# A change to a kernel

A Trainium2 kernel in Tile. Each change is traced through the code before it is run; then its result is given, and at the end why.

## The inputs

From the reference program:

~~~python
D_MODEL = 1024
BATCH = 1
SEQ = 256
DEPTH = 2
MEM_LEN = 256
RMS_EPS = 1e-6
ROPE_THETA = 500000.0
ROPE_FRACTION = 4
Q_BLOCK = 128
MOBA_HEADS = 6
MOBA_DIM = 64
MOBA_BLOCK = 256
MOBA_TOPK = 3
MOBA_Q_BLOCK = 64
DIFF_HEADS = 4
DIFF_QK_DIM = 32
DIFF_V_DIM = 64
SB_HEADS = 6
SB_DIM = 64
XATTN_HEADS = 4
XATTN_DIM = 128
MOBA_W = MOBA_HEADS * MOBA_DIM
DIFF_QK_W = DIFF_HEADS * 2 * DIFF_QK_DIM
DIFF_W = DIFF_HEADS * DIFF_V_DIM
SB_W = SB_HEADS * SB_DIM
D_MIX = MOBA_W + DIFF_W + SB_W
IN_SPLIT_SIZES = (MOBA_W, MOBA_W, MOBA_W, MOBA_W,
                  DIFF_QK_W, DIFF_QK_W, DIFF_W, DIFF_W,
                  SB_W, SB_W, SB_W, SB_W)
D_IN = 4 * MOBA_W + 2 * DIFF_QK_W + 2 * DIFF_W + 4 * SB_W
XATTN_W = XATTN_HEADS * XATTN_DIM
CHUNK = 64
N_META = 16
META_PAD = CHUNK - N_META
HEAD_DIM = 64
A_HEADS = 8
IDX_HEADS = 8
IDX_DIM = 64
DSA_MAX_K = 256
A_QBLK = 64
B_HEADS = 8
B_VDIM = 2 * HEAD_DIM
C_HEADS = 8
C_KV_HEADS = 2
C_WINDOW = 128
D_WIDTH = 512
D_FF = 2816
def setup_inputs(seed=0):
    out = dict(first_inputs(seed))
    for name, value in second_inputs(seed + 1).items():
        if name != "x":
            out[name + "_2"] = value
    return out
def setup_inputs(seed=0):
    import zlib
    import numpy as np
    out = dict(_drawn_inputs(seed))
    spreads = {}
    factors = {'diff_lambda_q1': 5.412,
     'diff_head_norm_g': 3.951,
     'xattn_norm_g': 7.955,
     'mem_norm_g': 5.571,
     'ev_a_q_norm_2': 8.0,
     'ev_a_k_norm_2': 8.0,
     'od_c_q_norm_2': 8.0,
     'od_c_k_norm_2': 8.0,
     'od_c_sinks_2': 8.0,
     'od_d_scale_2': 3.012}
    for name, (base, spread) in spreads.items():
        noise = np.random.default_rng([zlib.crc32(name.encode()), seed]).standard_normal(out[name].shape)
        drawn = base * np.exp(spread * noise) if base else spread * noise
        out[name] = __import__('jax').numpy.asarray(drawn.astype(out[name].dtype))
    for name, factor in factors.items():
        out[name] = (out[name] * factor).astype(out[name].dtype)
    return out
~~~

## The kernel

This version passes the check below. Parts that the changes do not touch are left out, as marked.

~~~python
import math
from contextlib import ExitStack
import numpy as np
import concourse.bass as bass
import concourse.tile as tile
from concourse import mybir
from concourse._compat import with_exitstack
F32 = mybir.dt.float32
F32R = mybir.dt.float32r
BF16 = mybir.dt.bfloat16
I32 = mybir.dt.int32
AF = mybir.ActivationFunctionType
OP = mybir.AluOpType
AX = mybir.AxisListType
PSUM = bass.MemoryType.PSUM
P = 128
# ... lines 17 to 19 left out
T1 = 256
META = 16
# ... lines 22 to 27 left out
INV64 = [1.0, 0.193922758102417, 0.03760603070259094, 0.00729266507551074,
         0.001414213445968926, 0.00027424818836152554, 5.3182957344688475e-05,
         1.0313385246263351e-05]
INV32 = [1.0, 0.03760603070259094, 0.001414213445968926, 5.3182957344688475e-05]
# ... lines 32 to 43 left out
TWO_PI = 6.28125, 0.0019350051879882812, 3.019916050561733e-07
TURN = 12582912.0
G_ATTN, G_XATTN, G_MEM, G_FINAL, G_FFN1, G_MIX, G_FFN2, G_DSCALE, G_HEADS = (
    0, 16, 32, 48, 56, 72, 88, 104, 108)
G_ROWS = 114
def shape_constants():
    cols, at, n, part = [], {}, 0, []
    def put(name, a):
        nonlocal n
        a = np.asarray(a, np.float32)
        full = np.zeros((P, a.shape[1]), np.float32)
        full[: a.shape[0]] = a
        at[name] = (n, a.shape[1])
        cols.append(full)
        n += a.shape[1]
# ... lines 59 to 82 stand in the diff
    part.append(n)
    t = np.arange(T2)
    ang = t[None, :].astype(np.float32) * np.asarray(INVR, np.float32)[p % 32][:, None]
    put("rcos", np.cos(ang.astype(np.float64)))
    put("rsin", np.sin(ang.astype(np.float64)))
    chunk = (t + 48) // 64
    adm, win = [], []
    for q0, nq, nk, _ in SEGS:
        qc, kc = chunk[q0 : q0 + nq, None], chunk[None, :nk]
        adm.append(np.where(kc <= qc, 0.0, NEG))
        win.append(np.where((t[None, :nk] < META) | ((kc <= qc) & (kc >= qc - 2)), 0.0, NEG))
    adm, win = np.concatenate(adm, 1), np.concatenate(win, 1)
    put("adm", adm)
    put("adm2", 2 * adm + NEG)
    put("win", win)
    gam = np.log(1.0 - 2.0 ** (-5.0 - np.arange(8)))
# ... lines 99 to 105 stand in the diff
        self.name, self.kt, self.step, self.tokens, self.ncols = name, kt, step, tokens, ncols
        kk = min(8, 2048 // step)
        self.groups = []
        for g in range(0, ncols, step):
            n = min(step, ncols - g)
            self.groups.append((g, n, [(w, k0, min(kk, kt - k0), c0 + g, n) for k0 in range(0, kt, kk)]))
class Norm:
    def __init__(self, m, t, g0, t0=0):
        self.m, self.t, self.g0, self.t0 = m, t, g0, t0
        self.xs = [None] * KD
        self.acc = self.row = self.col = None
    def add(self, k, h):
# ... lines 118 to 121 left out
    def square(self, h, k):
# ... lines 123 to 125 left out
        if self.acc is None:
# ... lines 127 to 129 left out
        if k == KD - 1:
            m.spawn(self.stats(), 2)
            m.hold = lambda: self.row is not None
    def stats(self):
        m, nc, t = self.m, self.m.nc, self.t
        tk = m.toks(t)
        ps = m.pt()
        for i, t0 in enumerate(tk):
            nc.tensor.matmul(ps[:, i : i + 1], self.acc[:, t0 : t0 + P], m.c("ones")[:, :1], start=True, stop=True)
        self.col = m.mean_rsqrt(ps, len(tk), D, keep=True)
        yield 2
        self.row = m.spread(self.col, t)
class Model:
    def __init__(self, ctx, tc, io, out, probe=None):
        self.tc, self.nc, self.io, self.out = tc, tc.nc, io, out
        self.probe = probe or (lambda name, ap: None)
        pool = lambda name, **k: ctx.enter_context(tc.tile_pool(name=name, bufs=1, **k))
        self.cp, self.wp, self.ap, self.pp = pool("c"), pool("w"), pool("a"), pool("p", space=PSUM)
        self.now, self.tasks, self.lanes, self.evacs, self.lates, self.hold = 0, [], [], [], [], None
        self.plan = self.make_plan()
# ... lines 150 to 155 stand in the diff
    def lane(self, gens, width, stagger):
        self.lanes.append([list(gens), width, stagger, [], -99])
    def late(self, fn):
        self.lates.append(fn)
    @staticmethod
    def step(task, now):
        try:
            task[0] = now + (next(task[1]) or 1)
            return True
        except StopIteration:
            return False
    def tick(self):
        self.now += 1
        lates, self.lates = self.lates, []
        if self.hold is not None:
            self.run_tasks()
        if self.hold is None or self.hold():
# ... lines 173 to 179 left out
        for lane in self.lanes:
            gens, width, stagger, active, last = lane
            lane[3] = active = [t for t in active if t[0] > self.now or self.step(t, self.now)]
            if gens and len(active) < width and self.now >= last + stagger:
                task = [self.now, gens.pop(0)]
                lane[4] = self.now
                if self.step(task, self.now):
                    active.append(task)
# ... lines 188 to 193 left out
    def until(self, cond):
        for _ in range(400):
# ... lines 196 to 199 left out
    def fm(self, t=T2, dt=F32):
        return self.ap.tile([P, t], dt, tag="fm", name="fm", bufs=FM_BUFS)
    def vt(self, n=512):
        return self.ap.tile([P, n], F32, tag="vt", name="vt", bufs=VT_BUFS)
    def wide(self):
        halves = self.vt(), self.vt()
        return lambda c0, n: halves[c0 // 512][:, c0 % 512 : c0 % 512 + n]
    def small(self, n=48, dt=F32):
        return self.ap.tile([P, n], dt, tag="small", name="small", bufs=SMALL_BUFS)
    def kept(self, n=24):
        return self.ap.tile([P, n], F32, tag="kept", name="kept", bufs=8)
    def keep(self, n, name, dt=F32):
        return self.cp.tile([P, n], dt, name=name)
    def ps(self, tag, bufs):
        return self.pp.tile([P, 512], F32, tag=tag, name=tag, bufs=bufs)
    def pm(self):
        return self.ps("pm", 3)
    def pa(self):
        return self.ps("pa", 2)
    def pt(self):
        return self.ps("pt", 2)
    def po(self):
        return self.ps("po", 1)
    def c(self, name, rows=P):
        c0, n = AT[name]
        return self.const[:rows, c0 : c0 + n]
    def gain(self, i):
        return self.gains[:, i : i + 1]
    def make_plan(self):
        io, plan = self.io, []
        def put(*a, **k):
            plan.append(Proj(*a, **k))
        for l in range(DEPTH):
            w, kv = io["w_in"][l], io["w_xkv"]
            put("mqk", w, 0, 768, KD)
            put("mv", w, 768, 384, KD, 384, True)
            put("dv", w, 2048, 256, KD, 256, True)
            put("dqk", w, 1536, 512, KD)
            put("sv", w, 3328, 384, KD, 384, True)
            put("sqk", w, 2560, 768, KD)
            put("mg", w, 1152, 384, KD)
            put("dg", w, 2304, 256, KD)
            put("sg", w, 3712, 384, KD)
            if l == 0:
                put("memk", kv[0], 0, 512, KD)
# ... lines 245 to 261 left out
        for name, c0, n in (("ik", 2048, 72), ("iq", 1536, 512), ("av", 1024, 512), ("aqk", 0, 1024),
                            ("bv", 3144, 1024), ("bqk", 2120, 1024), ("bg", 4168, 1024)):
            put(name, w, c0, n, KD)
        put("ev", io["ev_w_out_2"][0], 0, D, 12)
        ffn(0, 2)
        ffn(1, 1)
        w = io["od_w_in_2"][0]
        for name, c0, n in (("ckv", 512, 256), ("cq", 0, 512), ("dx", 768, 512)):
            put(name, w, c0, n, KD)
        put("od", io["od_w_out_2"][0], 0, D, KD)
        ffn(1, 2)
        return plan
    def load_weights(self, pieces=1):
        w, k0, nk, c0, n = self.chunks[len(self.raws)]
        raw = self.wp.tile([P, 2048], F32, tag="raw", name="raw", bufs=3)[:, : nk * n].rearrange("p (k c) -> p k c", k=nk)
        for k in range(0, nk, nk // pieces):
            part = slice(k, k + nk // pieces)
            self.nc.sync.dma_start(raw[:, part], w[(k0 + k) * P : (k0 + part.stop) * P, c0 : c0 + n].rearrange("(k p) c -> p k c", p=P))
        self.raws.append(raw)
    def feed_weights(self, count):
        nc = self.nc
        for _ in range(count):
            i = len(self.parts)
            if self.parts and self.parts[-1][2] is not None:
# ... lines 286 to 289 left out
            if i == len(self.parts):
                while len(self.raws) <= min(i, len(self.chunks) - 1):
# ... lines 292 to 295 left out
                half = slice(0, nk // 2)
                self.parts.append([hi, lo, nk // 2])
            else:
                hi, lo, at = self.parts[i]
                half = slice(at, nk)
                self.parts[i][2] = None
            raw = self.raws[i][:, half]
            nc.scalar.activation(hi[:, half], raw, AF.Copy)
            low = lambda: nc.vector.tensor_sub(lo[:, half], raw, hi[:, half].bitcast(F32))
            if half.start:
# ... lines 306 to 312 left out
    def use_weights(self):
        i = self.used
        self.until(lambda: len(self.parts) > i and self.parts[i][2] is None and not self.lates or len(self.parts) > i + 1)
        return self.parts[i][:2]
    def split(self, x, t, into, at, scalar=None, now=False):
        nc = self.nc
        hi, lo = self.fm(t, F32R), self.fm(t, F32R)
        if scalar is None:
            nc.scalar.activation(hi, x, AF.Copy)
        else:
            nc.scalar.activation(hi, x, AF.Copy, scale=scalar)
        def low():
            if scalar is None:
                nc.vector.tensor_sub(lo, x, hi.bitcast(F32))
            else:
                nc.vector.scalar_tensor_tensor(lo, x, scalar, hi.bitcast(F32), op0=OP.mult, op1=OP.subtract)
            into[at] = (hi, lo)
        low() if now else self.late(low)
    def project(self, name, xs, evac, t=T2, t0=0):
        nc = self.nc
        job = next(self.plan)
        assert job.name == name, (job.name, name)
        for g, n, chunks in job.groups:
            outs = [(m, min(P, n - m)) for m in range(0, n, P)] if not job.tokens else [(0, P), (P, P)]
            pss = [self.pm() for _ in outs]
            for _, k0, nk, _, _ in chunks:
                hi, lo = self.use_weights()
                for i, ((m, mc), ps) in enumerate(zip(outs, pss)):
                    for half in (range(0, (nk + 1) // 2), range((nk + 1) // 2, nk)):
                        for k in half:
                            self.until(lambda: xs[k0 + k] is not None)
                            xh, xl = xs[k0 + k]
                            for j in range(3):
                                if job.tokens:
                                    a = (xh, xh, xl)[j][:, m : m + P]
                                    b = (hi, lo, hi)[j][:, k]
                                    o = ps[:, :n]
                                else:
# ... lines 351 to 358 stand in the diff
                            if k0 + nk == job.kt:
                                if job.tokens:
                                    self.evacs.append(lambda i=i, ps=ps: evac(i, g, n, ps))
                                else:
                                    self.evacs.append(lambda m=m, mc=mc, ps=ps: evac((g + m) // P, mc, ps))
                        self.tick()
    def newton(self, v, y, a):
        nc = self.nc
        nc.vector.tensor_single_scalar(y.bitcast(I32), v.bitcast(I32), 1, op=OP.logical_shift_right)
        nc.vector.tensor_scalar(y.bitcast(I32), y.bitcast(I32), -1.0, float(0x5F3759DF), op0=OP.mult, op1=OP.add)
        for _ in range(3):
            nc.vector.scalar_tensor_tensor(a, y, -0.5, y, op0=OP.mult, op1=OP.mult)
            nc.vector.tensor_mul(a, a, v)
            nc.vector.scalar_tensor_tensor(y, a, 1.5, y, op0=OP.add, op1=OP.mult)
    def rsqrt(self, v, n, keep=False):
        y = self.kept()[:, :n] if keep else self.small()[:, :n]
        self.newton(v, y, self.small()[:, :n])
# ... lines 376 to 378 left out
    def mean_rsqrt(self, ps, n, dim, keep=False):
        v = self.small()[:, :n]
        self.nc.vector.tensor_scalar(v, ps[:, :n], 1.0 / dim, EPS, op0=OP.mult, op1=OP.add)
        return self.rsqrt(v, n, keep)
    def spread(self, col, t):
        nc = self.nc
        ps = self.pt()
        for i, t0 in enumerate(self.toks(t)):
            nc.tensor.transpose(ps[:, t0 : t0 + P], col[:, i : i + 1].to_broadcast([P, P]), self.c("ident"))
        row = self.fm(t)
        nc.scalar.activation(row, ps[:, :t], AF.Copy)
        return row
    def head_factors(self, tiles, t, per, got):
        nc = self.nc
        sqs = []
        for x in tiles:
            sq = self.fm(t)
            nc.scalar.activation(sq, x, AF.Square)
            sqs.append(sq)
        yield 1
        ps = self.pt()
        n, nh = 32 * len(tiles), 2 * len(tiles)
        for j, sq in enumerate(sqs):
            nc.tensor.matmul(ps[32 * j : 32 * j + 32, :t], self.c("sums" if per == 2 else "ones"), sq, start=True, stop=True)
        x = self.fm(t)
        nc.scalar.activation(x[:n], ps[:n, :t], AF.Copy)
        yield 1
        ps = self.pt()
        tk = self.toks(t)
        for i, t0 in enumerate(tk):
            self.transposed(x[:n, t0 : t0 + P], n, ps[:, i * P : i * P + n])
        v = self.small()[:, : nh * len(tk)]
        nc.vector.tensor_scalar(
            v.rearrange("p (i h) -> p i h", h=nh),
            ps[:, : len(tk) * P].rearrange("p (i h r) -> p i h r", r=16, h=8)[:, :, :nh, 0],
            per / P, EPS, op0=OP.mult, op1=OP.add)
        col = self.rsqrt(v, nh * len(tk))
        yield 2
        ps = self.pt()
        for i, t0 in enumerate(tk):
            self.transposed(col[:, i * nh : (i + 1) * nh], P, ps[:nh, t0 : t0 + P])
        hi, lo = self.fm(t, F32R)[:nh], self.fm(t, F32R)[:nh]
        nc.scalar.activation(hi, ps[:nh, :t], AF.Copy)
        nc.vector.tensor_sub(lo, ps[:nh, :t], hi.bitcast(F32))
        yield 2
        for j in range(len(tiles)):
            ps = self.pt()
            sel = self.headsel[:nh, j * P : (j + 1) * P]
# ... lines 427 to 431 left out
    def exps(self, ps, segs, scale, init=None):
        nc = self.nc
        out, m, s = self.vt(), self.small(4), self.small(4)
        for i, (c0, n, mask) in enumerate(segs):
            o = out[:, c0 : c0 + n]
            nc.vector.tensor_tensor_reduce(
                o, ps[:, c0 : c0 + n], mask, scale=-scale, scalar=3e38 if init is None else init,
                op0=OP.add, op1=OP.min, accum_out=m[:, i : i + 1])
            nc.scalar.activation(o, o, AF.Exp, scale=-1.0, bias=m[:, i : i + 1], accum_out=s[:, i : i + 1])
        return out, m, s
    def over(self, out, segs, s):
        nc = self.nc
        r = self.small(4)
        nc.vector.reciprocal(r[:, : len(segs)], s[:, : len(segs)])
        for i, (c0, n, _) in enumerate(segs):
            o = out[:, c0 : c0 + n]
            nc.vector.tensor_scalar_mul(o, o, r[:, i : i + 1])
    def causal_scores(self, q, k, ps, strict=False):
# ... lines 450 to 454 left out
    def causal_flip(self, p):
        nc = self.nc
        pt = self.pt()
        for i in range(3):
            nc.tensor.transpose(pt[:, i * P : (i + 1) * P], p[:, i * P : (i + 1) * P], self.c("ident"))
        pts = self.vt()
        nc.scalar.activation(pts[:, :384], pt[:, :384], AF.Copy)
        return pts
    def causal_pair(self, pts, v, c0, got):
        nc = self.nc
        po = self.po()
        for i, p in enumerate(pts):
            nc.tensor.matmul(po[64 * i : 64 * i + 64, :T1], v[0][:, c0 + 64 * i : c0 + 64 * i + 64], p[:, :T1], start=True, stop=False)
        for i, p in enumerate(pts):
            nc.tensor.matmul(po[64 * i : 64 * i + 64, P:T1], v[1][:, c0 + 64 * i : c0 + 64 * i + 64], p[:, T1 : T1 + P], start=False, stop=True)
        got(po[:, :T1])
    def causal_segs(self):
        cm = self.c("causal")
        return (0, P, cm[:, P:]), (P, T1, cm)
    def scalar_copy(self, out, x):
        self.nc.scalar.activation(out, x, AF.Copy)
    def transposed(self, src, rows, dst):
        self.nc.tensor.transpose(dst, src, self.c("ident")[:rows, :rows])
    def setup(self):
        nc, io = self.nc, self.io
        self.const = self.keep(CONST.shape[1], "const")
        cut = [0, *PARTS, CONST.shape[1]]
        def constants(i):
            nc.sync.dma_start(self.const[:, cut[i] : cut[i + 1]], io["const"][:, cut[i] : cut[i + 1]])
# ... lines 484 to 491 stand in the diff
                for a in range(2):
# ... lines 493 to 530 stand in the diff
            (nc.vector.tensor_copy if name == "x" else self.scalar_copy)(tile_, ps[:, :T1])
            self.tx[name].append(tile_)
# ... lines 533 to 569 stand in the diff
            norm.add(k, by_features("x", k))
# ... lines 571 to 590 stand in the diff
            self.neglam = self.keep(2, "neglam")
            for i in range(2):
                nc.vector.tensor_mul(prod, lam[:, 2 * i], lam[:, 2 * i + 1])
                nc.vector.tensor_reduce(e[:, 2 * i : 2 * i + 2], prod.rearrange("p (l d) -> p l d", l=2), axis=AX.X, op=OP.add)
            nc.scalar.activation(e, e, AF.Exp)
            yield 1
            nc.vector.tensor_sub(self.neglam, e[:, 2:4], e[:, 0:2])
            for l in range(DEPTH):
                nc.vector.tensor_scalar_add(self.neglam[:, l : l + 1], self.neglam[:, l : l + 1], -self.lam_init(l))
                i = G_HEADS + 4 + l
                nc.vector.tensor_scalar_mul(self.gain(i), self.gain(i), 1.0 - self.lam_init(l))
            self.sinks, self.negsinks = sinks, self.keep(8, "negsinks")
            nc.vector.tensor_scalar_mul(self.negsinks, sinks, -1.0)
            self.gains2 = self.keep(KD, "gains2")
            nc.vector.tensor_mul(self.gains2, self.gains[:, G_FINAL : G_FINAL + KD], self.gains[:, G_FFN1 : G_FFN1 + KD])
            yield 1
            self.meta = self.keep(KD * META, "meta").rearrange("p (k t) -> p k t", k=KD)
            ps = self.pt()
            for k in range(KD):
                self.transposed(meta[k // 4][:, (k % 4) * P : (k % 4 + 1) * P], META, ps[:, k * META : (k + 1) * META])
            nc.vector.tensor_copy(self.meta, ps[:, : KD * META].rearrange("p (k t) -> p k t", k=KD))
            self.metahi, self.metalo = (
                self.keep(KD * META, n, F32R).rearrange("p (k t) -> p k t", k=KD) for n in ("metahi", "metalo"))
            sq = self.fm()
            for k in range(KD):
                gain = self.gain(G_FFN1 + k)
                nc.scalar.activation(self.metahi[:, k], self.meta[:, k], AF.Copy, scale=gain)
                nc.vector.scalar_tensor_tensor(self.metalo[:, k], self.meta[:, k], gain, self.metahi[:, k].bitcast(F32),
                                               op0=OP.mult, op1=OP.subtract)
            nc.scalar.activation(sq[:, : KD * META].rearrange("p (k t) -> p k t", k=KD), self.meta, AF.Square)
            self.metasq = self.keep(META, "metasq")
            nc.vector.tensor_reduce(self.metasq, sq[:, : KD * META].rearrange("p (k t) -> p t k", k=KD), axis=AX.X, op=OP.add)
            yield 1
            acc = None
            for k in range(KD):
                x = by_features("mem", k)
                yield 1
                sq = self.fm(T1)
                nc.scalar.activation(sq, x, AF.Square)
                if acc is None:
                    acc = sq
                else:
                    nc.gpsimd.tensor_add(acc, acc, sq)
            yield 3
            ps = self.pt()
            for i in range(2):
                nc.tensor.matmul(ps[:, i : i + 1], acc[:, i * P : (i + 1) * P], self.c("ones")[:, :1], start=True, stop=True)
            col = self.mean_rsqrt(ps, 2, D, keep=True)
# ... lines 639 to 645 stand in the diff
        return 0.8 - 0.6 * math.exp(-0.3 * l)
    def rotate(self, ps, t, perm, cos, sin, into, at):
        nc = self.nc
        x, a, out = (self.fm(t) for _ in range(3))
        hi, lo = self.fm(t, F32R), self.fm(t, F32R)
        nc.scalar.activation(hi, ps[:, :t], AF.Copy)
        nc.scalar.activation(x, ps[:, :t], AF.Copy)
        nc.vector.tensor_sub(lo, ps[:, :t], hi.bitcast(F32))
        nc.gpsimd.tensor_mul(a, x, cos)
        def rest():
            pr = self.pt()
            nc.tensor.matmul(pr[:, :t], self.perms[perm], hi, start=True, stop=False)
            nc.tensor.matmul(pr[:, :t], self.perms[perm], lo, start=False, stop=True)
            nc.vector.tensor_mul(x, pr[:, :t], sin)
            nc.gpsimd.tensor_add(out, a, x)
            into[at] = out
            return
            yield
        self.spawn(rest(), 1)
    def silu(self, ps, t, row, got):
        nc = self.nc
        x, th = self.fm(t), self.fm(t)
        nc.vector.scalar_tensor_tensor(x, ps[:, :t], 0.5, row, op0=OP.mult, op1=OP.mult)
        nc.scalar.activation(th, x, AF.Tanh)
        def rest():
            nc.vector.scalar_tensor_tensor(th, th, 1.0, x, op0=OP.add, op1=OP.mult)
            got(th)
        self.late(rest)
    def hybrid(self, l, hs, norm, after):
        nc = self.nc
        xs = norm.xs
        tables = []
        self.hold = lambda: len(tables) == 2
        def fold():
            while norm.row is None or len(self.rope) < 2:
                yield 1
            for c, s in self.rope:
                cr, sr = self.fm(T1), self.fm(T1)
                nc.gpsimd.tensor_mul(cr, c, norm.row)
                nc.gpsimd.tensor_mul(sr, s, norm.row)
                tables.append((cr, sr))
        self.spawn(fold(), 1)
        def rotated(name, tiles, perm, which):
            self.project(name, xs, lambda m, mc, ps: self.rotate(ps, T1, perm, *tables[which], tiles, m), T1)
        def values(name):
            v = [self.vt(), self.vt()]
            def evac(i, g, n, ps):
                nc.scalar.activation(v[i][:, g : g + n], ps[:, :n], AF.Copy, scale=norm.col[:, i : i + 1])
# ... lines 694 to 697 left out
        def merge(j):
            while gates[j] is None:
# ... lines 700 to 703 left out
        def done(j, po):
            o = self.fm(T1)
            nc.scalar.activation(o, po, AF.Copy)
            outs[j] = o
        def moba(j):
            while mqk[3 + j] is None:
                yield 1
            ps_ = []
            for i in range(2):
                ps, sl = self.pa(), slice(64 * i, 64 * i + 64)
                self.causal_scores(mqk[j][sl], mqk[3 + j][sl], ps)
                ps_.append(self.exps(ps, segs, 0.125))
# ... lines 716 to 718 left out
            for p, _, s in ps_:
                self.over(p, segs, s)
            yield 1
            pts = []
            for p, _, _ in ps_:
                pts.append(self.causal_flip(p))
                yield 1
            yield 1
            self.causal_pair(pts, mv, P * j, lambda po: done(j, po))
            yield 1
            yield from merge(j)
        mqk = [None] * 6
        rotated("mqk", mqk, "perm64", 0)
        mv = values("mv")
        self.until(lambda: not self.evacs)
        self.lane([moba(j) for j in range(3)], 2, 5)
        def diff(j):
            while dqk[2 + j] is None:
                yield 1
            pts = []
            for i in range(2):
                pr = []
                for c in range(2):
                    ps, sl = self.pa(), slice(64 * i + 32 * c, 64 * i + 32 * c + 32)
                    self.causal_scores(dqk[j][sl], dqk[2 + j][sl], ps)
                    pr.append(self.exps(ps, segs, 32**-0.5))
                    yield 1
                yield 1
                (p0, _, s0), (p1, _, s1) = pr
                r0, r1 = self.small(4), self.small(4)
                nc.vector.reciprocal(r0[:, :2], s0[:, :2])
                nc.vector.reciprocal(r1[:, :2], s1[:, :2])
                nc.vector.tensor_scalar_mul(r1[:, :2], r1[:, :2], self.neglam[:, l : l + 1])
                for n, (c0, nn, _) in enumerate(segs):
                    a, b = p0[:, c0 : c0 + nn], p1[:, c0 : c0 + nn]
                    nc.vector.tensor_scalar_mul(b, b, r1[:, n : n + 1])
                    nc.vector.scalar_tensor_tensor(a, a, r0[:, n : n + 1], b, op0=OP.mult, op1=OP.add)
                yield 1
                pts.append(self.causal_flip(p0))
                yield 1
            yield 1
            self.causal_pair(pts, dv, P * j, lambda po: done(3 + j, po))
            yield 1
            g = self.gain(G_HEADS + 4 + l)
            def got(_, rows):
                nc.vector.scalar_tensor_tensor(outs[3 + j], outs[3 + j], g, rows, op0=OP.mult, op1=OP.mult)
            yield from self.head_factors([outs[3 + j]], T1, 2, got)
            yield from merge(3 + j)
        dv = values("dv")
        dqk = [None] * 4
        self.lane([diff(j) for j in range(2)], 2, 6)
        rotated("dqk", dqk, "perm32", 1)
        def stick(j):
            while sqk[3 + j] is None:
                yield 1
            bs, es = [], []
            for i in range(2):
                ps, sl = self.pa(), slice(64 * i, 64 * i + 64)
                self.causal_scores(sqk[j][sl], sqk[3 + j][sl], ps, strict=True)
                e = self.vt()
                nc.scalar.activation(e[:, :384], ps[:, :384], AF.Exp, scale=0.125)
                es.append(e)
                yield 1
            for e in es:
                a, beta, inc = self.vt(), self.vt(), self.vt()
                n = 384
                nc.vector.tensor_scalar(a[:, :n], e[:, :n], 1e30, 1.0, op0=OP.min, op1=OP.add)
                nc.vector.reciprocal(a[:, :n], a[:, :n])
                nc.vector.scalar_tensor_tensor(beta[:, :n], e[:, :n], 1e30, a[:, :n], op0=OP.min, op1=OP.mult)
                for c0, n in ((0, P), (P, T1)):
                    nc.vector.tensor_tensor_scan(
                        inc[:, c0 : c0 + n][:, ::-1], a[:, c0 : c0 + n][:, ::-1], e[:, c0 : c0 + n][:, ::-1],
                        initial=1.0, op0=OP.mult, op1=OP.bypass)
                for c0, n in ((0, P), (P, T1)):
                    nc.gpsimd.tensor_mul(beta[:, c0 : c0 + n - 1], beta[:, c0 : c0 + n - 1], inc[:, c0 + 1 : c0 + n])
                bs.append(beta)
                yield 2
            pts = []
            for b in bs:
                pts.append(self.causal_flip(b))
                yield 1
            yield 1
            self.causal_pair(pts, sv, P * j, lambda po: done(5 + j, po))
            yield 1
            yield from merge(5 + j)
        sqk = [None] * 6
        def evac_s(m, mc, ps):
            o = self.fm(T1)
            nc.vector.tensor_mul(o, ps[:, :T1], norm.row)
            sqk[m] = o
        sv = values("sv")
        self.lane([stick(j) for j in range(3)], 2, 6)
        if l == 0:
            self.spawn(self.mem_operand(0), 6)
        self.project("sqk", xs, evac_s, T1)
        for name, j in (("mg", 0), ("dg", 3), ("sg", 5)):
            def evac_g(m, mc, ps, j=j):
                def got(o):
                    gates[j + m] = o
                self.silu(ps, T1, norm.row, got)
            self.project(name, xs, evac_g, T1)
        if l == 0:
            self.memory(0, "memk")
            self.memory(0, "memv")
            self.spawn(self.mem_operand(1), 4)
        self.residual("wout", merged, hs, T1, after)
    def residual(self, name, xs, hs, t, after, factor=None, t0=0):
        nc = self.nc
        def evac(m, mc, ps):
            h = hs[m][:, t0 : t0 + t]
            if factor is None:
                nc.vector.tensor_add(h, ps[:, :t], h)
            else:
                nc.vector.scalar_tensor_tensor(h, ps[:, :t], factor, h, op0=OP.mult, op1=OP.add)
            after.add(m, hs[m])
        self.project(name, xs, evac, t)
        self.until(lambda: not self.evacs)
    def mem_operand(self, l):
        for k in range(KD):
            self.split(self.tx["mem"][k], T1, self.memxs[l], k, self.gain(G_MEM + 8 * l + k))
            yield 1
    def memory(self, l, name):
        nc = self.nc
        if l not in self.memkv:
            self.memkv[l] = [None] * 4, [self.vt(), self.vt()]
        xs, (keys, v) = self.memxs[l], self.memkv[l]
        col, row = self.memstats
        def evac(m, mc, ps):
            o = self.fm(T1)
            nc.vector.tensor_mul(o, ps[:, :T1], row)
            keys[m] = o
        def evac_v(i, g, n, ps):
            nc.scalar.activation(v[i][:, g : g + n], ps[:, :n], AF.Copy, scale=col[:, i : i + 1])
        self.project(name, xs, evac if name == "memk" else evac_v, T1)
    def cross(self, l, hs, norm, after):
# ... lines 854 to 857 left out
        def head(h):
            while qs[h] is None:
                yield 1
            q = qs[h]
            sc = self.pa()
# ... lines 863 to 876 left out
            pt = self.pt()
# ... lines 878 to 886 left out
            po = self.po()
# ... lines 888 to 904 left out
    def hidden(self, norm):
        nc, t = self.nc, norm.t
        act, gates = [None] * KF, [None] * KF
        for j in range(KF // 2):
# ... lines 909 to 912 left out
            def evac_u(m, mc, ps, j=j):
                u = self.fm(t)
                nc.vector.tensor_mul(u, ps[:, :t], norm.row)
                def rest():
                    while gates[2 * j + m] is None:
                        yield 1
                    nc.vector.tensor_mul(u, u, gates[2 * j + m])
                    self.split(u, t, act, 2 * j + m)
                    gates[2 * j + m] = None
# ... lines 922 to 936 left out
    def by_tokens(self, tiles, toks, out):
        nc = self.nc
        for k0 in range(0, len(tiles), 4):
            part = tiles[k0 : k0 + 4]
# ... lines 941 to 947 left out
    def flip_pair(self, ps_):
        nc = self.nc
        small = self.vt()
        out = []
        for p in ps_:
            pt = self.pt()
# ... lines 954 to 959 left out
        pt = self.pt()
# ... lines 961 to 965 left out
    def pv_pair(self, flipped, v, c0s):
        nc = self.nc
        small, big = flipped
        po = self.po()
        for which in range(3):
# ... lines 971 to 980 left out
    def even(self, hs, norm, after):
# ... lines 982 to 1057 left out
        def first():
# ... lines 1059 to 1061 left out
            by = lambda a, n=8: a[:META, : n * META].rearrange("p (h k) -> p h k", h=n)
# ... lines 1063 to 1092 left out
        def sparse(j):
# ... lines 1094 to 1109 left out
            po = self.pv_pair(fl, v, (128 * j, 128 * j + 64))
# ... lines 1111 to 1115 left out
        tables = self.fm(), self.fm()
# ... lines 1117 to 1130 left out
        def retention(h0):
# ... lines 1132 to 1134 left out
            for h in (h0, h0 + 1):
# ... lines 1136 to 1138 left out
                sc = self.vt()
# ... lines 1140 to 1144 left out
            for h, sc in zip((h0, h0 + 1), scs):
                po = self.po()
# ... lines 1147 to 1176 left out
    def odd(self, hs, norm, after):
# ... lines 1178 to 1214 left out
        def window(j):
# ... lines 1216 to 1235 left out
            po = self.pv_pair(fl, v, (64 * (j // 2), 64 * (j // 2)))
# ... lines 1237 to 1280 left out
    def run(self, stop=None):
# ... lines 1282 to 1295 left out
        for l in range(DEPTH):
            after = Norm(self, T2, G_MIX + 8 * l)
            self.feed(hs, norm, after)
            self.probe(f"ffn1_{l}", hs)
            norm, after = after, Norm(self, (T2, T1)[l], G_FFN2 + 8 * l, (0, META)[l])
            (self.even, self.odd)[l](hs, norm, after)
            self.probe(f"mixer_{l}", hs)
            if l == 0:
                norm, after = after, Norm(self, T2, G_FFN1 + 8)
# ... lines 1305 to 1308 left out
class Join(Norm):
# ... lines 1310 to 1312 left out
    def add(self, k, h):
# ... lines 1314 to 1316 left out
        nc.scalar.activation(hi[:, META:], h, AF.Copy, scale=gg)
        nc.scalar.activation(sq1[:, META:], h, AF.Square)
        nc.scalar.activation(sq[:, META:], h, AF.Square, scale=m.gain(G_FINAL + k))
# ... lines 1320 to 1327 left out
        def low():
            nc.vector.scalar_tensor_tensor(lo[:, META:], h, gg, hi[:, META:].bitcast(F32), op0=OP.mult, op1=OP.subtract)
# ... lines 1330 to 1332 left out
            self.h1.append(h)
        m.late(low)
        if k == KD - 1:
            m.spawn(self.stats(), 2)
            m.hold = lambda: self.row is not None
    def stats(self):
        m, nc = self.m, self.m.nc
        tk = m.toks(T2)
        ps = m.pt()
        for i, t0 in enumerate(tk):
            for j, acc in enumerate((self.acc1, self.acc)):
                nc.tensor.matmul(ps[:, 3 * j + i : 3 * j + i + 1], acc[:, t0 : t0 + P], m.c("ones")[:, :1], start=True, stop=True)
        col1 = m.mean_rsqrt(ps, 3, D, keep=True)
        nc.vector.memset(col1[:META, 0:1], 1.0)
        v = m.small(4)[:, :3]
        nc.vector.tensor_mul(v, ps[:, 3:6], col1)
        nc.vector.tensor_mul(v, v, col1)
        nc.vector.tensor_scalar(v, v, 1.0 / D, EPS, op0=OP.mult, op1=OP.add)
# ... lines 1351 to 1353 left out
        self.row = m.spread(self.col, T2)
        yield 4
        row1 = m.spread(col1, T2)
        for k, h in enumerate(self.h1):
            yield 2
            x = m.fm()
            nc.gpsimd.tensor_copy(x[:, :META], m.meta[:, k])
            nc.vector.scalar_tensor_tensor(x[:, META:], h, m.gain(G_FINAL + k), row1[:, META:], op0=OP.mult, op1=OP.mult)
            self.hs[k] = x
@with_exitstack
def whole_kernel(ctx: ExitStack, tc: tile.TileContext, io, out):
    Model(ctx, tc, io, out).run()
_INS = [
    "x", "mem", "positions", "attn_norm_g", "w_in", "w_out", "diff_lambda_q1", "diff_lambda_k1",
    "diff_lambda_q2", "diff_lambda_k2", "diff_head_norm_g", "xattn_norm_g", "mem_norm_g", "w_xq",
    "w_xkv", "w_xo", "final_norm_g", "meta_tokens_2", "ffn1_norm_2", "ffn1_w_in_2", "ffn1_w_out_2",
    "mix_norm_2", "ffn2_norm_2", "ffn2_w_in_2", "ffn2_w_out_2", "ev_w_in_2", "ev_a_q_norm_2",
    "ev_a_k_norm_2", "ev_w_out_2", "od_w_in_2", "od_c_q_norm_2", "od_c_k_norm_2", "od_c_sinks_2",
    "od_d_mix_2", "od_d_scale_2", "od_w_out_2",
]
def kernel(**inputs):
    import concourse.bacc as _bacc
# ... lines 1376 to 1382 stand in the diff
    with tile.TileContext(nc) as tc:
        whole_kernel(tc, io, out)
    r = _run(nc, [arrays], core_ids=[0])
    return r.results[0]["out"]
~~~

## The check

Each version is built for the chip and then run in the instruction-level simulator with its race detector on. The run must end, and the outputs must be finite and agree with the reference within bounds. A version can fail by a data race, a semaphore race, a deadlock, NaN or inf, wrong values, a read of memory that it has not written, or a refusal by the build. The simulator fills memory that was never written with NaN and refuses most reads of bytes that still belong to an earlier tile. Tile gives a tile its slot at its first write; tiles of one tag take their slots in the order in which the code first writes them, while other ready work may be reordered; a deadlock over slots is found when the kernel is built.

## Change 1, to the kernel above

~~~diff
--- before.py
+++ after.py
@@ -59,24 +59,9 @@
     p = np.arange(P)
     put("ident", np.eye(P))
     put("ones", np.ones((P, 32)))
-    inv = np.zeros((P, 2), np.float32)
-    perm = np.zeros((3, P, P))
-    for which, (dim, half, table) in enumerate(((64, 8, INV64), (32, 4, INV32), (64, 32, None))):
-        for m in range(P):
-            d = m % dim
-            if d < 2 * half:
-                if table:
-                    inv[m, which] = table[d % half]
-                if d < half:
-                    perm[which, m + half, m] = -1.0
-                else:
-                    perm[which, m - half, m] = 1.0
-    put("inv", inv)
+    put("inv", np.tile(np.asarray(INV64 + INV32)[None], (P, 1)))
     part.append(n)
-    for which, name in enumerate(("perm64", "perm32", "permr")):
-        put(name, perm[which])
     put("sums", p[:, None] // 64 == np.arange(32)[None] // 16)
-    put("heads", p[:, None] == np.arange(512)[None] // 64)
     causal = np.where(p[None, :] <= p[:, None], 0.0, NEG)
     put("causal", np.concatenate([np.zeros((P, P)), causal], 1))
     put("strict", np.where(p[None, :] < p[:, None], 0.0, NEG))
@@ -99,7 +84,24 @@
     rel = t[None, :] - p[:, None]
     dec = [np.where(rel >= 0, np.exp(np.maximum(rel, 0) * g) * 0.125, 0.0) for g in gam]
     return np.concatenate(cols, 1), at, part, np.stack(dec).astype(np.float32)
+def passing_constants():
+    p = np.arange(P)
+    perm = np.zeros((3, P, P))
+    spread = np.zeros((4, P, P))
+    for which, (dim, half) in enumerate(((64, 8), (32, 4), (64, 32))):
+        for m in range(P):
+            d = m % dim
+            if d < 2 * half:
+                perm[which, m + half if d < half else m - half, m] = -1.0 if d < half else 1.0
+            if which < 2:
+                row = 8 * which + d % half
+                spread[2 * which, 12 + row if d < 2 * half else 24, m] = 1.0
+                if d < 2 * half:
+                    spread[2 * which + 1, row, m] = 1.0
+    heads = p[:, None] == np.arange(512)[None] // 64
+    return np.stack([np.concatenate([*perm, np.zeros((P, P))], 1), np.concatenate(spread, 1), heads]).astype(np.float32)
 CONST, AT, PARTS, DECAY = shape_constants()
+PASSING = passing_constants()
 FM_BUFS, VT_BUFS, SMALL_BUFS = 76, 16, 14
 class Proj:
     def __init__(self, name, w, c0, ncols, kt, step=256, tokens=False):
@@ -150,6 +152,7 @@
         self.chunks = [c for p in self.plan for _, _, cs in p.groups for c in cs]
         self.raws, self.parts, self.used, self.ahead = [], [], 0, 0
         self.plan = iter(self.plan)
+        self.first = True
         self.memxs, self.memkv = [[None] * KD, [None] * KD], {}
     def spawn(self, gen, delay=1):
         self.tasks.append([self.now + delay, gen])
@@ -351,8 +354,11 @@
                                     a = (hi, hi, lo)[j][:, k, m : m + mc]
                                     b = (xh, xl, xh)[j][:, t0 : t0 + t]
                                     o = ps[:mc, :t]
-                                nc.tensor.matmul(o, a, b, start=(k0 + k == 0 and j == 0),
-                                                 stop=(k0 + k == job.kt - 1 and j == 2))
+                                ins = nc.tensor.matmul(o, a, b, start=(k0 + k == 0 and j == 0),
+                                                       stop=(k0 + k == job.kt - 1 and j == 2))
+                                if self.first:
+                                    self.tc.keep_in_program_order(ins)
+                                    self.first = False
                         if half.stop == nk:
                             if i == len(outs) - 1:
                                 self.used += 1
@@ -484,8 +490,8 @@
         constants(0)
         ga = self.vt()[:16, :P]
         nc.scalar.dma_start(ga, io["attn_norm_g"].rearrange("l (k p) -> (l k) p", p=P))
-        pos = self.fm(T1, I32)
-        nc.scalar.dma_start(pos, io["positions"][0].partition_broadcast(P))
+        pos = self.small(2, I32)
+        nc.scalar.dma_start(pos, io["positions"][0].rearrange("(a p) -> p a", p=P))
         raws = {"x": [self.vt() for _ in range(4)], "mem": [self.vt() for _ in range(4)]}
         def load(name):
             for half in range(2):
@@ -493,38 +499,46 @@
                     nc.sync.dma_start(raws[name][2 * half + a], io[name][0, a * P : (a + 1) * P, half * 512 : half * 512 + 512])
         load("x")
         self.load_weights(2)
+        tables = [self.vt() for _ in range(3)]
+        for i in range(2):
+            nc.sync.dma_start(tables[i], io["passing"][i])
         self.load_weights()
         constants(1)
         self.load_weights()
-        load("mem")
         g = self.vt()[:, :P]
         lam = self.vt()[:, :256].rearrange("p (i c) -> p i c", i=4)
         sinks = self.keep(8, "sinks")
         meta = [self.vt()[:META], self.vt()[:META]]
         def vectors():
             nc.vector.memset(g, 0.0)
-            for at, name in ((G_MEM, "mem_norm_g"), (G_XATTN, "xattn_norm_g"),
-                             (G_FFN1, "ffn1_norm_2"), (G_MIX, "mix_norm_2"), (G_FFN2, "ffn2_norm_2")):
-                nc.gpsimd.dma_start(g[at : at + 16], io[name].rearrange("l (k p) -> (l k) p", p=P))
-            nc.gpsimd.dma_start(g[G_FINAL : G_FINAL + 8], io["final_norm_g"].rearrange("(k p) -> k p", p=P))
-            nc.gpsimd.dma_start(g[G_DSCALE : G_DSCALE + 4], io["od_d_scale_2"].rearrange("l (k p) -> (l k) p", p=P))
+            load("mem")
+            yield 1
+            todo = [(g[at : at + 16], io[name].rearrange("l (k p) -> (l k) p", p=P)) for at, name in (
+                (G_MEM, "mem_norm_g"), (G_XATTN, "xattn_norm_g"), (G_FFN1, "ffn1_norm_2"), (G_MIX, "mix_norm_2"),
+                (G_FFN2, "ffn2_norm_2"))]
+            todo.append((g[G_FINAL : G_FINAL + 8], io["final_norm_g"].rearrange("(k p) -> k p", p=P)))
+            todo.append((g[G_DSCALE : G_DSCALE + 4], io["od_d_scale_2"].rearrange("l (k p) -> (l k) p", p=P)))
             heads = [io[n][0:1] for n in ("ev_a_q_norm_2", "ev_a_k_norm_2", "od_c_q_norm_2", "od_c_k_norm_2")]
             heads += [io["diff_head_norm_g"][l : l + 1] for l in range(DEPTH)]
             for i, a in enumerate(heads):
-                nc.gpsimd.dma_start(g[G_HEADS + i : G_HEADS + i + 1].rearrange("p (r d) -> p r d", r=2),
-                                    a.unsqueeze(1).to_broadcast([1, 2, 64]))
+                todo.append((g[G_HEADS + i : G_HEADS + i + 1].rearrange("p (r d) -> p r d", r=2),
+                             a.unsqueeze(1).to_broadcast([1, 2, 64])))
             for i, n in enumerate(("q1", "k1", "q2", "k2")):
-                nc.gpsimd.dma_start(lam[:, i], io[f"diff_lambda_{n}"].rearrange("l d -> (l d)").partition_broadcast(P))
-            nc.gpsimd.dma_start(sinks, io["od_c_sinks_2"][0].partition_broadcast(P))
+                todo.append((lam[:, i], io[f"diff_lambda_{n}"].rearrange("l d -> (l d)").partition_broadcast(P)))
+            todo.append((sinks, io["od_c_sinks_2"][0].partition_broadcast(P)))
             for half in range(2):
-                nc.gpsimd.dma_start(meta[half], io["meta_tokens_2"][:, half * 512 : half * 512 + 512])
+                todo.append((meta[half], io["meta_tokens_2"][:, half * 512 : half * 512 + 512]))
+            todo.append((tables[2], io["passing"][2]))
+            for a, b in todo:
+                nc.sync.dma_start(a, b)
+                yield 1
         self.gains = self.keep(G_ROWS, "gains")
         ps = self.pt()
         self.transposed(ga, 16, ps[:, :16])
         nc.vector.tensor_copy(self.gains[:, :16], ps[:, :16])
         self.tx = {"x": [], "mem": []}
         def by_features(name, k):
-            ps = self.pt()
+            ps = (self.pm, self.pm, self.pm, self.pa, self.pa, self.pt, self.pt, self.po)[k]() if name == "x" else self.pt()
             for a in range(2):
                 self.transposed(raws[name][2 * (k // 4) + a][:, (k % 4) * P : (k % 4 + 1) * P], P, ps[:, a * P : (a + 1) * P])
             tile_ = self.fm(T1)
@@ -533,37 +547,50 @@
             return tile_
         self.rope = []
         self.perms = {}
-        for name in ("perm64", "perm32"):
+        for name in ("perm64", "perm32", "permr"):
             self.perms[name] = self.keep(P, name, F32R)
         def angles():
-            posf = self.fm(T1)
-            eng = nc.gpsimd
+            eng = nc.vector
+            posf = self.small(2)
             eng.tensor_copy(posf, pos)
-            rs = []
+            r, k, kh, sc = self.small(24), self.small(24), self.small(24), self.small(50)
+            by = lambda a: a.rearrange("p (a f) -> p a f", a=2)
+            eng.tensor_mul(by(r), self.c("inv").unsqueeze(1).to_broadcast([P, 2, 12]),
+                           posf.unsqueeze(2).to_broadcast([P, 2, 12]))
+            eng.tensor_scalar(k, r, 1.0 / (2 * math.pi), TURN, op0=OP.mult, op1=OP.add)
+            eng.tensor_scalar_add(k, k, -TURN)
+            eng.tensor_scalar(kh, k, 2.0**-12, TURN, op0=OP.mult, op1=OP.add)
+            eng.tensor_scalar(kh, kh, -TURN, 4096.0, op0=OP.add, op1=OP.mult)
+            eng.tensor_sub(k, k, kh)
+            for part in TWO_PI:
+                for a in (kh, k):
+                    eng.scalar_tensor_tensor(r, a, -part, r, op0=OP.mult, op1=OP.add)
+            eng.tensor_scalar(r, r, 3.1415925, -3.1415925, op0=OP.min, op1=OP.max)
+            sins, coss = by(sc)[:, :, 0:12], by(sc)[:, :, 12:24]
+            nc.scalar.activation(sins, by(r), AF.Sin)
+            nc.scalar.activation(coss, by(r), AF.Sin, scale=0.5)
+            eng.tensor_mul(coss, coss, coss)
+            eng.tensor_scalar(coss, coss, -2.0, 1.0, op0=OP.mult, op1=OP.add)
+            eng.memset(by(sc)[:, :, 24:25], 1.0)
+            yield 2
+            ps = self.pt()
             for i in range(2):
-                r, k, kh, m = self.fm(T1), self.fm(T1), self.fm(T1), self.fm(T1)
-                eng.tensor_scalar(r, posf, self.c("inv")[:, i : i + 1], None, op0=OP.mult)
-                eng.tensor_scalar(k, r, 1.0 / (2 * math.pi), TURN, op0=OP.mult, op1=OP.add)
-                eng.tensor_scalar(k, k, -TURN, None, op0=OP.add)
-                eng.tensor_scalar(kh, k, 2.0**-12, TURN, op0=OP.mult, op1=OP.add)
-                eng.tensor_scalar(kh, kh, -TURN, 4096.0, op0=OP.add, op1=OP.mult)
-                eng.tensor_sub(k, k, kh)
-                for part in TWO_PI:
-                    for a in (kh, k):
-                        eng.tensor_scalar(m, a, part, None, op0=OP.mult)
-                        eng.tensor_sub(r, r, m)
-                eng.tensor_scalar(r, r, 3.1415925, -3.1415925, op0=OP.min, op1=OP.max)
-                rs.append(r)
-            yield 1
-            for name in ("perm64", "perm32"):
-                nc.gpsimd.tensor_copy(self.perms[name], self.c(name))
-            for r in rs:
-                s, c = self.fm(T1), self.fm(T1)
-                nc.scalar.activation(s, r, AF.Sin)
-                nc.scalar.activation(c, r, AF.Sin, scale=0.5)
-                nc.gpsimd.tensor_mul(c, c, c)
-                nc.gpsimd.tensor_scalar(c, c, -2.0, 1.0, op0=OP.mult, op1=OP.add)
-                self.rope.append((c, s))
+                self.transposed(by(sc)[:, i], P, ps[:25, i * P : (i + 1) * P])
+            rows = self.fm(T1)
+            eng.tensor_copy(rows[:25], ps[:25, :T1])
+            for i, name in enumerate(("perm64", "perm32", "permr")):
+                nc.gpsimd.tensor_copy(self.perms[name], tables[0][:, i * P : (i + 1) * P])
+            yield 1
+            full = []
+            for i in range(4):
+                ps = self.pt()
+                nc.tensor.matmul(ps[:, :T1], tables[1][:25, i * P : (i + 1) * P], rows[:25], start=True, stop=True)
+                t = self.fm(T1)
+                nc.scalar.activation(t, ps[:, :T1], AF.Copy)
+                full.append(t)
+                if i % 2:
+                    yield 1
+            self.rope += [tuple(full[:2]), tuple(full[2:])]
         norm = Norm(self, T1, G_ATTN)
         self.spawn(angles(), 1)
         for k in range(KD):
@@ -571,20 +598,18 @@
             self.tick()
         self.ahead = 2
         def rest():
-            vectors()
-            yield 8
+            yield from vectors()
+            yield 4
             ps = self.pt()
             self.transposed(g, P, ps[:, :P])
             nc.vector.tensor_copy(self.gains[:, 16:], ps[:, 16:G_ROWS])
-            self.perms["permr"] = self.keep(P, "permr", F32R)
-            nc.vector.tensor_copy(self.perms["permr"], self.c("permr"))
             yield 1
             constants(2)
             self.identb, self.strictb = self.keep(P, "identb", BF16), self.keep(P, "strictb", BF16)
             nc.vector.tensor_copy(self.identb, self.c("ident"))
             nc.vector.tensor_copy(self.strictb, self.c("strict"))
             self.headsel = self.keep(512, "headsel", F32R)
-            nc.vector.tensor_copy(self.headsel, self.c("heads"))
+            nc.vector.tensor_copy(self.headsel, tables[2])
             yield 1
             prod = self.fm()[:, :64]
             e = self.small()[:, :4]
@@ -639,7 +664,7 @@
             yield 3
             self.memstats = col, self.spread(col, T1)
         self.memstats = None
-        self.spawn(rest(), 12)
+        self.spawn(rest(), 6)
         return norm
     @staticmethod
     def lam_init(l):
@@ -1376,7 +1401,7 @@
     from concourse.bass_utils import run_bass_kernel_spmd as _run
     nc = _bacc.Bacc("TRN2", target_bir_lowering=False, num_devices=1)
     arrays = {f"in_{n}": np.ascontiguousarray(inputs[n]) for n in _INS}
-    arrays["in_const"], arrays["in_decay"] = CONST, DECAY
+    arrays["in_const"], arrays["in_decay"], arrays["in_passing"] = CONST, DECAY, PASSING
     io = {n[3:]: nc.dram_tensor(n, a.shape, mybir.dt.from_np(a.dtype), kind="ExternalInput").ap()
           for n, a in arrays.items()}
     out = nc.dram_tensor("out", (1, T1, D), F32, kind="ExternalOutput").ap()
~~~

### Trace

1. The hunks in order.
- `shape_constants`: `inv` becomes a [128, 12] row table. The three perms and `heads` leave the constant tile.
- `passing_constants`: a new array [3, 128, 512] holding perms, spread matrices and head selectors.
- `Model`: gains `self.first`.
- `project`: the first matmul goes through `keep_in_program_order`.
- `setup`: `pos` becomes a [128, 2] tile of tag `small`. Three more `vt` tiles named `tables` appear, two loaded early.
- - `load("mem")` moves into `vectors`, now a generator that issues one sync DMA per tick after it.
- `by_features` for x spreads over `pm`, `pa`, `pt`, `po`.
- `angles`: computes 24 angles per partition, transposes them, and expands them by matmul.
- `permr` and `headsel` come from `tables`. `rest` is spawned at 6 instead of 12.
- `kernel`: one new input, `in_passing`.

2. Array shapes. `np.concatenate([*perm, np.zeros((P, P))], 1)` is 128 x 512, `np.concatenate(spread, 1)` is 128 x 512, and `heads` is 128 x 512. The stack is [3,128,512], and each `io["passing"][i]` fills one `vt` of 512 columns. The dict comprehension over `arrays` supplies `io["passing"]`.

3. Does the cut list still index properly? `part.append(n)` now follows `inv`; part 0 holds ident, ones and inv, which are all that setup needs early. `sums` and `causal` are loaded by `constants(1)`, before `moba` reads the mask. `c("sums")` is still present. No printed reader of `c("heads")` or `c("perm64")` remains.

4. Perm values. For which=0, m=0: d=0<8, entry [8,0] is -1. For m=8: entry [0,8] is +1. For m=16: nothing. The old code gave the same. For which=2, half=32: m=0 puts -1 at row 32 and m=63 puts +1 at row 31. Equal again.

5. Expansion rows. `sc` viewed as [P,2,25] has sines in 0..11, cosines in 12..23 and 1.0 in 24. Spread 0, m=0: row 12, the cosine of INV64[0]. m=15: d%8=7, row 19. m=16: row 24, giving 1. Spread 1: rows 0..7, and none for m=16, giving sine 0. Spread 2, m=0: row 8+0, so 12+8=20, the first INV32 cosine. m=7: row 23. Spread 3: rows 8..11. Token order: `"(a p) -> p a"` puts token a*128+p at column a, and the transposes write columns i*128 onward. Both halves match. `full[:2]` is (cos, sin), the order that `for c, s in self.rope` unpacks.

6. Operand legality. The transpose input is [128,25] with a 128 x 128 identity, output 25 rows in PSUM. The matmul has K=25, M=128, N=256, in plain fp32, within one bank of 512 columns. `eng` is VectorE, and `eng.tensor_copy(rows[:25], ps[:25, :T1])` has one PSUM input. The GpSimd copies of perms read SBUF only. Each selection column has a single 1, so finite values pass through, and only rows 0..24 are read, all of them written.

7. Range. `r` is clamped to ±3.1415925 before `Sin`, and the cosine uses 1-2·sin²(r/2). `-part` in `scalar_tensor_tensor` does the old multiply and subtract in one instruction. Values agree to fp32 rounding.

8. PSUM for x. Tiles `pm` x3, `pa` x2, `pt` x2, `po` x1 make 8 banks, the total. Each is copied out at once, by `tensor_copy` for x, so later tiles of those tags have a reader already in code order. `angles` takes `pt` tiles in between, each also drained in its own step, except one held across no yield. Nothing stays pinned.

9. `small` slots: pos, posf, r, k, kh, sc are 6 of 14, and the last read of `sc` is at the transpose. `sc` has 50 columns, 200 bytes against 192 before; the growth is negligible.

10. `vt` slots. Setup needs ga, 4 x, 4 mem, 3 tables, g, lam, 2 meta = 16, exactly `VT_BUFS`. ga and the x tiles have their last reader inside setup, and `tables[0]` and `tables[1]` inside `angles`. Remaining from setup: mem 4, g, lam, meta 2, `tables[2]` = 9. Adding mv 2 and dv 2 gives 13, leaving 3 for attention.

11. Can that cycle? Let N be the tick at the end of setup. `tables[2]` is written near N+27, g is read near N+32, `headsel` near N+33, lam near N+34. About N+31, 13 static tiles, two `pts` of moba(1) and one `exps` of diff(0) may reach 16. A 17th write would then wait for a slot, for instance that of g, whose reader `self.transposed(g, P, ps[:, :P])` needs only its DMAs and a `pt` bank. The pt users before it in code are fed by tiles already granted. lam and `tables[2]` likewise need no further `vt`. Ready work may be reordered, so printed lines show no cycle, although slack is thin.

12. Delayed producers. `rest` starts at N+6, the DMA steps run N+7..N+27, then `yield 4` to N+32, `headsel` at N+33, neglam created at N+34 and computed at N+35. The old order had it near N+23. Who reads first? mqk takes 12 ticks, mv 8, dv 4, and dqk[2] is ready about N+31 or later. diff(0) then spends three or four steps before `self.neglam[:, l : l + 1]`: about N+34 to N+35. That is a near miss. Extra ticks inside `use_weights`, `until` and the evacuation pace would move the reader later, and lines of `until` and of the evacuation are left out. A read before the write is possible in the tightest count but is not shown.

13. Memory side. mem tiles come out at N+37..N+44. `mem_operand(0)` is spawned after the sv projection, at least 40 ticks in, with delay 6, so its first read is about N+46. `memstats` is set near N+48, long before `memory`. `headsel` at N+33 precedes `head_factors`, which follows both flips of diff(0).

14. `vectors` on sync: `memset(g)` precedes the DMAs in code, and Tile orders overlapping writes. All DMAs are plain, with no cast. The many small DMAs share rings, but completion is waited on by semaphore. The Trainium skill does not say what `keep_in_program_order` does; nothing printed makes one matmul a hazard.

15. Weighing. The riskiest new access is the first read of `neglam`, with the producer some 12 ticks later than before; its margin lies in unseen pacing, with the read of `vt` slots second. Every value and shape traced agrees. The forecast is a pass, with an unwritten read as the leading alternative.

Verdict before the run: it passes the check (chance of passing: 69 in 100).

### Result

The version read memory that it had not written, or went out of bounds.

~~~text
RuntimeError: Attempt to read data for sbuf tensor neglam_1048 (id: 206) accessed memory that's uninitialized
~~~

## Trying a fix

Step 12 found it: `neglam_1048` is `self.neglam`, published by `keep(2, "neglam")` one `yield 1` before its `tensor_sub`. `diff` met that gap after `rest` got later. Tile and writes must share one step; moving the yield below the gain loop keeps every allocation's tick.

~~~diff
--- before.py
+++ after.py
@@ -619,5 +619,4 @@
                 nc.vector.tensor_reduce(e[:, 2 * i : 2 * i + 2], prod.rearrange("p (l d) -> p l d", l=2), axis=AX.X, op=OP.add)
             nc.scalar.activation(e, e, AF.Exp)
-            yield 1
             nc.vector.tensor_sub(self.neglam, e[:, 2:4], e[:, 0:2])
             for l in range(DEPTH):
@@ -625,4 +624,5 @@
                 i = G_HEADS + 4 + l
                 nc.vector.tensor_scalar_mul(self.gain(i), self.gain(i), 1.0 - self.lam_init(l))
+            yield 1
             self.sinks, self.negsinks = sinks, self.keep(8, "negsinks")
             nc.vector.tensor_scalar_mul(self.negsinks, sinks, -1.0)
~~~

The failing read found the attribute, so it came after `keep`; now `tensor_sub`, the `lam_init` addition and the gain scaling come in that same step, before any reader can see the tile. No tile, slot or yield is added and later steps keep their ticks, so `vt` pressure is as in the version that built. What remains is a second fault hidden behind this one, such as wrong values or a race in the new rope tables. Chance of passing: 88 in 100.

The patched version passed the check.

The pass confirms that the unwritten read of `neglam` is gone and that no second fault was behind it in the check; it was not run on a chip. The patch cures the fault: the tile becomes reachable only in the step that also traces its writes. It gives up nothing of the change. `diff` still has no wait, so if `rest` came later still, `diff` would find no attribute when the kernel is traced. The tile and its writes need not share one step in every cure: a condition in `diff` that waits for the write would also do.

## Why change 1 failed

Tile orders accesses in the order in which they are traced, so a later write cannot serve an earlier read. The rule comes from the message and from the code's emission order. The old kernel had no guard either; its early schedule, with the write at N+23, protected it. On a chip the multiply would take stale SBUF bytes as lambda, so the output would be harmed (not run).

The trace in hindsight. Step 12 went wrong, and step 15 followed it. Step 12 put the read and the write within a tick of each other, quoted no wait between them, called it "a near miss", and let pacing that is not printed decide for the reader being late enough.

The printed code already gave cause for the opposite weighting. `diff` tests only `dqk`, and the producer had moved 12 ticks later, into the reader's range. Step 12 listed the tick that creates the tile and the tick that writes it, without drawing that the tile can be reached unwritten between them.

Step 15 names this read as the riskiest access but quotes no line that closes it; none exists. The slot suspicion of step 11 stayed open on the printed lines; the patched version, which leaves every `vt` request at its tick, built and passed, so it did not come true. Two slips had no part in the failure: step 6 gives each selection column a single 1, although some columns hold none, as step 5 says; and in step 13 the last `yield 3` puts `memstats` near N+51, not N+48.

To carry over. When a change moves a first write later or a first read earlier, for instance by spreading setup work over more generator steps, count the tick of each first write against the first read in concurrently stepped generators. If only tick pacing keeps them apart and the counts meet, treat the read as unprotected unless a printed condition waits for the write, or the tile is published only in the step that writes it, which turns a read that is too early into a missing attribute while the kernel is traced.
